# A change to a kernel

A Trainium2 kernel in raw Bass. Each change is traced through the code before it is run; then its result is given, and at the end why.

## The inputs

From the reference program:

~~~python
D_MODEL = 1024
BATCH = 1
SEQ = 512
DEPTH = 1
GMLP_WIDTH = 512
GMLP_GROUPS = 8
GMLP_HEAD = GMLP_WIDTH // GMLP_GROUPS
CHUNK = 128
S5_WIDTH = 256
S5_GROUP_CH = 16
S5_GROUPS = S5_WIDTH // S5_GROUP_CH
S5_STATE = 64
P_TOTAL = 2 * GMLP_WIDTH + S5_WIDTH + 2 * D_MODEL
N_EXPERTS = 16
CAPACITY_FACTOR = 2
EXPERT_FF = 2048
EPS = 1e-6
D_MIX = D_MODEL
D_LRU = D_MIX // 2
LRU_HEADS = 8
LRU_HEAD_DIM = D_LRU // LRU_HEADS
LRU_CONV = 4
LRU_C = 8.0
D_RET = D_MIX - D_LRU
RET_HEADS = 4
RET_HEAD_DIM = D_RET // RET_HEADS
RET_CHUNK = 128
ROPE_BASE = 10000.0
D_IN = 2 * D_LRU + 4 * D_RET
SPLITS = (D_LRU, 2 * D_LRU, 2 * D_LRU + D_RET, 2 * D_LRU + 2 * D_RET, 2 * D_LRU + 3 * D_RET)
D_FF = 3 * D_MODEL
FFN_CONV = 3
NORM_EPS = 1e-6
_drawn_inputs = setup_inputs
def setup_inputs(seed=0):
    out = dict(first_inputs(seed))
    for name, value in second_inputs(seed + 1).items():
        if name != "x":
            out[name + "_2"] = value
    return out
def setup_inputs(seed=0):
    import zlib
    import numpy as np
    out = dict(_drawn_inputs(seed))
    spreads = {}
    factors = {'b_gate': 5.367,
     'gmlp_ln_g': 4.205,
     'gmlp_ln_b': 3.741,
     's5_lam_re': 64.0,
     's5_b_re': 2.79,
     's5_b_im': 2.812,
     's5_c_im': 2.756,
     's5_b_glu': 8.0,
     'norm2_g': 2.862,
     'lru_gate_a_b_2': 29.639,
     'lru_gate_x_b_2': 8.0,
     'ret_norm_gain_2': 3.051,
     'ffn_conv_b_2': 4.537,
     'lru_norm_gain_2': 2.677}
    for name, (base, spread) in spreads.items():
        noise = np.random.default_rng([zlib.crc32(name.encode()), seed]).standard_normal(out[name].shape)
        drawn = base * np.exp(spread * noise) if base else spread * noise
        out[name] = __import__('jax').numpy.asarray(drawn.astype(out[name].dtype))
    for name, factor in factors.items():
        out[name] = (out[name] * factor).astype(out[name].dtype)
    return out
~~~

## The kernel

This version passes the check below. Parts that the changes do not touch are left out, as marked.

~~~python
import math
from contextlib import ExitStack
import concourse.bass as bass
import concourse.mybir as mybir
import numpy as np
from concourse.alu_op_type import AluOpType as ALU
F32 = mybir.dt.float32
F32R = mybir.dt.float32r
U32 = mybir.dt.uint32
ACT = mybir.ActivationFunctionType
AX = mybir.AxisListType
P = 128
SEQ, D = 512, 1024
NT, KD = SEQ // P, D // P
# ... lines 15 to 19 left out
NE, CAP, FF = 16, 64, 2048
# ... lines 21 to 29 left out
NXS = 8
NXD = NXS // 2
XCH = 4096
# ... lines 33 to 38 left out
def constants():
# ... lines 40 to 47 left out
    for e in range(NE):
        c[e, C_MSK + e * CAP:C_MSK + (e + 1) * CAP] = 1.0
# ... lines 50 to 64 left out
def lay_out(i):
# ... lines 66 to 86 left out
    more = {
# ... lines 88 to 90 left out
        "w_down_q": i["w_down"][0][NE - 1].reshape(4, P, 4, 4, 256).transpose(1, 3, 0, 2, 4).reshape(P, 4, XCH),
# ... lines 92 to 97 left out
class Chain:
    def __init__(self, eng, sem):
        self.eng, self.sem, self.n, self.base = eng, sem, 0, None
    def link(self, ins):
        self.n += 1
        ins.then_inc(self.sem, 1)
        self.eng.wait_ge(self.sem, self.n if self.base is None else self.base + self.n)
    def loop(self, i, n0, per):
        self.base, self.n = i * per, n0
    def after(self, n):
        self.base, self.n = None, n
# ... lines 109 to 112 left out
def weight_chunks(w):
    first = group(w["w_in"], 1024, 8, 256) + group(w["w_in"], 512, 8)
    for c in (1280, 2304, 1792, 0, 2816):
        first += group(w["w_in"], c, 8)
    for h in range(2):
        first += group(w["w_up_a"], 512 * h, 4) + group(w["w_up_b"], 512 * h, 2)
    for h in range(2):
        first += group(w["w_out"], 512 * h, 8)
    return first
# ... lines 122 to 135 left out
def build(nc, w, out):
    ctx = ExitStack()
    with ctx:
        BASE = 16512
        def at(name, shape, dt, off):
            return nc.alloc_sbuf_tensor_at(name, shape, dt, offset=BASE + int(off * 1024))
        sems, chains = {}, {}
        def sem(name):
            if name not in sems:
                sems[name] = ctx.enter_context(nc.semaphore(name))
            return sems[name]
# ... lines 147 to 156 left out
        B = 102
# ... lines 158 to 174 left out
        U = at("U", [P, SG, NB], F32, 24)
        HS = at("HS", [P, 4, 15 * SH], F32, 28)
        stok = at("stok", [P, NT, SW], F32, B + 68)
        sblk = at("sblk", [NB, BL * SW], F32, B + 60)
        sblkg = at("sblkg", [NB, BL * SW], F32, 16)
        vg = at("vg", [P, NT, GW], F32, B + 36)
        lnv = at("lnv", [P, 2, GW], F32, B + 72)
        wsT = at("wsT", [P, NG, P], F32, B + 100)
        bsb = at("bsb", [P, 4, P], F32, 28)
        wglu = at("wglu", [P, 2, SW], F32, 30)
        Zs = at("Zs", [P, 2, SG, NB], F32, B)
        T2 = at("T2", [P, 2, SG, NB], F32, B + 8)
        Sn = at("Sn", [P, 2, SG, NB], F32, B + 8)
        WT = at("WT", [P, 2, SG, NB], F32, B + 76)
        RD = at("RD", [P, SG, NB], F32, B + 84)
        DS = at("DS", [P, 2, SG, NB], F32, B + 92)
        ga = [at(f"ga{h}", [P, 4, SEQ], F32, B + (44, 60)[h]) for h in range(2)]
        gb = [at(f"gb{h}", [P, 4, SEQ], F32, B + (52, 76)[h]) for h in range(2)]
        uT = at("uT", [P, 4, SEQ], F32, B + 68)
        ztmp = at("ztmp", [P, 4, SEQ], F32, B)
        bah = at("bah", [P, 4, SEQ], F32R, B + 36)
        bal = at("bal", [P, 4, SEQ], F32R, B + 84)
        yblk = at("yblk", [P, BL, P], F32, B + 92)
        ytok = at("ytok", [P, NT, SW], F32, 16)
        yT = at("yT", [P, 2, SEQ], F32, B + 68)
        sg = at("sg", [P, 2, SEQ], F32, B + 72)
        bbh = at("bbh", [P, 2, SEQ], F32R, B + 92)
        bbl = at("bbl", [P, 2, SEQ], F32R, B + 96)
        htk = at("htk", [P, NT, D], F32, B + 73)
        wr = at("wr", [P, KD, NE], F32, B + 32)
        wrg = at("wrg", [P, KD, 32], F32, B + 32.5)
        s1 = at("s1", [P, NT, P], F32, B + 34)
        sqx = at("sqx", [P, KD, SEQ], F32, B + 57)
        part = at("part", [P, P], F32, B + 51)
        cst2 = at("cst2", [P, NCONST - NSMALL], F32, B + 38)
        iota = cst2[:, C_IOTA - NSMALL:C_IOTA - NSMALL + SEQ]
        msk = cst2[0:NE, C_MSK - NSMALL:C_MSK - NSMALL + NE * CAP]
        lgw = at("lg", [P, NT, 32], F32, B + 44)
        lg = lgw[:, :, 0:NE]
        st = at("st", [P, 4, NT], F32, B + 44.5)
        rtk = st[:, 3, :]
        sc = [at(f"sc{j}", [48, SEQ // 2], F32, B + 45 + j) for j in range(2)]
        top = at("top", [48, CAP], F32, B + 47)
        idx = at("idx", [48, CAP], U32, B + 47.25)
        other = at("other", [NE, 2, CAP], F32, B + 47.5)
        mine = at("mine", [NE, CAP], F32, B + 48)
        pick_a = at("pick_a", [NE, CAP], F32, B + 48.25)
        iv2 = at("iv2", [NE, 2, P], F32, B + 49)
        idm = at("idm", [NE, NE, CAP], F32, B + 51)
        idxb = at("idxb", [P, (NE + 2) * CAP], F32, B + 56)
        ivc = at("ivc", [P, 2, NE], F32, B + 55.5)
        cur = at("cur", [P, 2, 2], F32, B + 55.75)
        xe = at("xe", [P, KD, P], F32, B + 61)
        hid = at("hid", [P, 1024], F32, B + 65)
        hidT = at("hidT", [P, KD, P], F32, B + 69)
        yy = at("yy", [P, D], F32, B + 45)
# ... lines 231 to 236 stand in the diff
        kr = at("kr", [P, RH, SEQ], F32, B)
        v2 = at("v2", [P, NT, RH * HD], F32, B + 8)
        gl = at("gl", [P, 4, SEQ], F32, B + 16)
        rl = at("rl", [P, SEQ], F32, B + 16)
        r12 = at("r12", [P, SEQ], F32, B + 24)
        r1 = at("r1", [P, SEQ], F32, B + 28)
        sw = [at(f"sw{j}", [P, 1280], F32, B + (40, 26)[j]) for j in range(2)]
        sel = at("sel", [P, RH, P], F32, B + 46)
        sqs = at("sqs", [P, KD, SEQ], F32, B + 57)
        pick2 = at("pick2", [P, P], F32, B + 32)
        yyh = at("yyh", [P, D], F32R, B + 8)
        yyl = at("yyl", [P, D], F32R, B + 12)
        t1r = at("t1r", [P, SEQ], F32R, B + 53)
        qr = at("qr", [P, RH, SEQ], F32, B + 32)
        qs = at("qs", [P, RH, SEQ], F32, B + 40)
        lx = at("lx", [P, 4, SEQ], F32, B + 48)
        aA = at("aA", [P, 4, SEQ], F32, B + 48)
        ml = at("ml", [P, 4, SEQ], F32R, B + 48)
        xc = at("xc", [P, 4, SEQ], F32, B + 56)
        mh = at("mh", [P, 4, SEQ], F32R, B + 56)
        rA = at("rA", [P, 4, SEQ], F32, B + 64)
        iA = at("iA", [P, 4, SEQ], F32, B + 72)
        dec = at("dec", [P, RH, SEQ], F32, B + 72)
        rot = at("rot", [P, 2, SEQ], F32, B + 80)
        bd = at("bd", [P, 2, 4, P], F32, B + 84)
        gr = at("gr", [P, 4, SEQ], F32, 72)
        ca = at("ca", [P, 4, SEQ], F32, B)
        cv = at("cv", [P, 4, SEQ], F32, B + 8)
        aH = [at(f"aH{j}", [P, 4, SEQ], F32R, B + 16 + 8 * j) for j in range(2)]
        aL = [at(f"aL{j}", [P, 4, SEQ], F32R, B + 32 + 8 * j) for j in range(2)]
        fy = [at(f"fy{j}", [P, 4, SEQ], F32, B + 48 + 8 * j) for j in range(2)]
        xg = at("xg", [P, KD, SEQ], F32, B + 48)
        xo = at("xo", [P, NT, D], F32, B)
        r4 = at("r4", [P, SEQ], F32, B + 64)
        sq2 = at("sq2", [P, KD, SEQ], F32, B + 66)
        fp = at("fp", [P, 2, 2, 4, 4], F32, B + 88)
        gxx, gss, rtok = sm[:, 8:16], sm[:, 16:24], sm[:, 24:28]
        vmean = sm[:, 32:48]
        hot = sm[:, 150:198]
        pick = sm[:, 256:384]
        rs = [sm[:, 384 + 128 * j:512 + 128 * j] for j in range(2)]
        def lz(j):
            return sm[:, 200 + 4 * j:204 + 4 * j]
        ps = ctx.enter_context(nc.psum_tensor("ps", [P, 8, 512], F32))
        PP, QQ = 0, 4
        ident = cst[:, C_ID:C_ID + P]
        eps = sm[:, 0:1]
        ones = cst[:, C_ONE:C_ONE + P]
        first = weight_chunks(w)
        NFIRST = len(first)
        NEXP = NFIRST
        NX = 12 * NE
        second = second_chunks(w)
        NFFN = NEXP + len(second)
        chunks = dict(enumerate(first)) | {NEXP + j: c for j, c in second.items()}
        in_first = [len(range(slot, NFIRST, 2)) if slot < 2 else 0 for slot in range(NRAW)]
# ... lines 293 to 296 left out
        def expert_rows(m, i=None):
            e, j = divmod(m, 6)
            first = e if i is None else i * 2 + e
            if j < 4:
                return (wg, wu)[j // 2][bass.ds(first * D + 512 * (j % 2), 512), :].rearrange("(p k) n -> p k n", k=4)
            return wd[bass.ds(first * FF + 1024 * (j - 4), 1024), :].rearrange("(p k) n -> p k n", k=8)
# ... lines 303 to 312 left out
        def load_chunk(sp, n, i=None, chunk=None):
# ... lines 314 to 343 left out
        def dense(pe, bank, n0, ktiles, ah, al, token_major, nn=512, i=None, between=None):
            step = CH // nn
            n = n0
            for k0 in range(0, ktiles, step):
# ... lines 348 to 353 left out
                for part in range(2):
# ... lines 355 to 357 left out
                    for m in range(4):
                        for kk in range(nk):
                            k = k0 + kk
                            if token_major:
                                wv = wt[:, kk * nn:(kk + 1) * nn]
                                ops = [(t[:, k, m * P:(m + 1) * P], wv) for t in ((ah, al), (ah,))[part]]
                            else:
                                wv = wt[:, kk * nn + m * P:kk * nn + (m + 1) * P]
                                ops = [(wv, t[:, k, :]) for t in ((ah, al), (ah,))[part]]
                            for q, (l, r) in enumerate(ops):
                                mm = pe.matmul(ps[:, bank + m, 0:nn if token_major else SEQ], l, r,
                                               start=(k == 0 and part == 0 and q == 0),
                                               stop=(last and part == 1 and kk == nk - 1))
                mm.then_inc(sem("pe_used"), 1)
                n += 1
        def chunk_mms(pe, n, bank, k0, nk, ah, al, token_major=False, opens=True, closes=True, by_tile=None, each=None,
                      after={}, lo_behind=False):
            slot = ring(n)[0]
            def one(part, m, kk):
                wt = (hi, lo)[part][slot]
                k = k0 + kk
                if token_major:
                    wv = wt[:, kk * 512:(kk + 1) * 512]
                    ops = [(t[:, k, m * P:(m + 1) * P], wv) for t in ((ah, al), (ah,))[part]]
                else:
                    wv = wt[:, kk * 512 + m * P:kk * 512 + (m + 1) * P]
                    ops = [(wv, t[:, k, :]) for t in ((ah, al), (ah,))[part]]
                for q, (l, r) in enumerate(ops):
                    mm = pe.matmul(ps[:, bank + m, :], l, r, start=(opens and kk == 0 and part == 0 and q == 0),
                                   stop=(closes and part == 1 and kk == nk - 1))
                return mm
            pe.wait_ge(sem("hi_done"), n + 1)
            if lo_behind:
                for part in range(2):
                    if part == 1:
                        pe.wait_ge(sem("lo_done"), n + 1)
                    for kk in range(nk):
                        if part == 0:
                            pe.wait_ge(sem(by_tile[0]), by_tile[1] + kk)
                        for m in range(4):
                            mm = one(part, m, kk)
                        if (part, kk) in after:
                            after[part, kk]()
            elif by_tile:
                pe.wait_ge(sem("lo_done"), n + 1)
                for kk in range(nk):
                    pe.wait_ge(sem(by_tile[0]), by_tile[1] + kk)
                    for part in range(2):
                        for m in range(4):
                            mm = one(part, m, kk)
                    if kk in after:
                        after[kk]()
            elif each:
                pe.wait_ge(sem("lo_done"), n + 1)
                for m in range(4):
                    for part in range(2):
                        for kk in range(nk):
                            mm = one(part, m, kk)
                    if m < 3:
                        mm.then_inc(sem(each), 1)
                    if m in after:
                        after[m]()
            else:
                for part in range(2):
                    if part == 1:
                        pe.wait_ge(sem("lo_done"), n + 1)
                    for m in range(4):
                        for kk in range(nk):
                            mm = one(part, m, kk)
                        if (part, m) in after:
                            after[part, m]()
            mm.then_inc(sem("pe_used"), 1)
        def squares(i):
            return (sq, rb) if i < 2 else (sq2, r4)
        def norm_squares(act, i, x, ready, tiles=range(KD)):
            for k in tiles:
                name, value = ready(k)
                act.wait_ge(sem(name), value)
                act.activation(squares(i)[0][:, k, :], x[:, k, :], ACT.Square).then_inc(sem("nrm_sq"), 1)
        NSQ, NTH = {0: 0, 1: KD, 4: 4 * KD, 5: 5 * KD}, {0: 1, 4: 3, 5: 4}
        def norm_sums(pe, i, bank, tiles=range(KD)):
            for k in tiles:
                pe.wait_ge(sem("nrm_sq"), NSQ[i] + k + 1)
                mm = pe.matmul(ps[:, bank, :], ones, squares(i)[0][:, k, :], start=(k == 0), stop=(k == KD - 1))
                if k == KD - 1:
                    mm.then_inc(sem("nrm_ps"), 1)
        def strip_sums(pe, i, bank):
            for k in range(KD):
                pe.wait_ge(sem("nrm_sq"), NSQ[i] + k + 1)
                for t in range(NT):
                    mm = pe.matmul(strip(bank, t), ones[:, 0:32], squares(i)[0][:, k, t * P:(t + 1) * P],
                                   start=(k == 0), stop=(k == KD - 1))
            mm.then_inc(sem("nrm_ps"), 1)
        def strip(bank, t, c=0):
            return ps[32 * t:32 * t + 32, bank, c:c + P]
        def strip_spread(pe, r, bank, c):
            for t in range(NT):
                mm = pe.matmul(ps[:, bank + t, c:c + P], pick[32 * t:32 * t + 32], r[32 * t:32 * t + 32],
                               start=True, stop=True)
            return mm
        def strip_root(act, i, bank):
            act.wait_ge(sem("nrm_ps"), NTH[i])
            act.wait_ge(sem("set_done"), 1)
            act.activation(rs[0], ps[:, bank, 0:P], ACT.Sqrt, scale=1.0 / D, bias=eps).then_inc(sem("nrm_rms"), 1)
        def norm_root(act, i, bank):
            act.wait_ge(sem("nrm_ps"), NTH[i])
            act.wait_ge(sem("set_done"), 1)
            act.activation(squares(i)[1][:], ps[:, bank, :], ACT.Sqrt, scale=1.0 / D, bias=eps) \
                .then_inc(sem("nrm_rms"), 1)
        block = ctx.enter_context(nc.Block())
        GB, UB, YB, TB = 0, 2, 4, 5
        def x_sem(n):
            return sem(f"x_in{(3, 4, 5, 2)[n % NXS // 2]}")
# ... lines 471 to 481 stand in the diff
            return sem(f"x_in{(5, 0, 1, 2)[q]}")
        def q_arrived(pe, q):
            pe.wait_ge(q_sem(q), (16 * (NX // NXS + 2), 32, 32, 16 * (NX // NXS + 3))[q])
        def gather(pe, k, each=False):
            o = ps[:, TB + k // 2 % 2, (k % 2) * P:(k % 2 + 1) * P]
            for t in range(NT):
                if each:
                    pe.wait_ge(sem("s1_done"), t + 1)
                mm = pe.matmul(o, htk[:, t, k * P:(k + 1) * P], s1[:, t, :], start=(t == 0), stop=(t == NT - 1))
            if k % 2:
                mm.then_inc(sem("gx_ps"), 1)
        def scatter(pe, i, q):
            if q == 0:
                pe.wait_ge(sem("yy_done"), i * 4 + 1)
                pe.wait_ge(sem("t1_done"), i + 1)
            for m in (2 * q, 2 * q + 1):
                if m >= 3:
                    pe.wait_ge(sem("sc_taken"), i * KD + (m - 1))
                mm = pe.matmul(ps[:, TB + m % 3, :], yy[:, m * P:(m + 1) * P], t1[:], start=True, stop=True)
                mm.then_inc(sem("sc_ps"), 1)
        def taken_up_to(pe, first):
            pe.wait_ge(sem("qq_taken"), first + 1)
            return {(0, m): lambda m=m: pe.wait_ge(sem("qq_taken"), first + m + 2) for m in range(3)}
        ZQ = (2, 3, 0, 1)
        def first_pe(pe):
            def tables(q):
                pe.wait_ge(sem("tab_q"), q + 1)
                pe.wait_ge(sem("s_tok"), NT)
                if q:
                    pe.wait_ge(sem("vt_done"), 2 * q)
                for r in range(2):
                    for g in range(GQ):
                        mm = pe.transpose(ps[:, PP + r, g * P:(g + 1) * P],
                                          V[q % 2][:, r, g].rearrange("p t h -> p (t h)"), ident)
                mm.then_inc(sem("v_ps"), 1)
                if q == 1:
                    pe.wait_ge(sem("u_done"), 2)
                if q >= 2:
                    pe.wait_ge(sem("hs_done"), q - 1)
                bank = PP + 2 + q % 2
                for n, (c0, c1, side, lag) in enumerate(((0, 8, 1, 1), (8, 15, 0, 0), (7, 8, 0, 8))):
                    for r in range(2):
                        for j in range(4):
                            g = GQ * q + j
                            mm = pe.matmul(ps[32 * j:32 * j + 32, bank, c0 * SH:c1 * SH],
                                           BF[side][:, r * SG + g:r * SG + g + 2, :].rearrange("p a h -> p (a h)"),
                                           CL[:, r, g, lag:lag + c1 - c0, :].rearrange("p t h -> p (t h)"),
                                           start=(n == 0 and r == 0), stop=(n == 2 and r == 1))
                mm.then_inc(sem("h_ps"), 1)
            for k in range(KD):
                if k % 4 == 0:
                    pe.wait_ge(sem(("c0_hi", "hi_done")[k // 4]), 1)
                    pe.wait_ge(sem(("c0_lo", "lo_done")[k // 4]), 1)
                pe.wait_ge(sem("xl_done"), k + 1)
                for m in range(4):
                    o = ps[:, PP + m, 0:SW]
# ... lines 538 to 632 left out
        def first_act(act, a):
# ... lines 634 to 686 left out
            def gate(dst, half, second, name, first):
                for m in range(4):
                    act.wait_ge(sem("qq_taken"), first + m + 1)
# ... lines 690 to 745 left out
        def first_dve(dve, L):
# ... lines 747 to 969 left out
            make_lo(dve, 19)
            dve.memset(wrg[:], 0.0)
            dve.wait_ge(sem("wr_in"), 32)
            L(dve.memset(lgw[:], 0.0))
            tt(wrg[:, :, 0:NE], wr[:], gains[:, 1, :].unsqueeze(2).to_broadcast([P, KD, NE]), ALU.mult) \
                .then_inc(sem("wrg_done"), 1)
            dve.wait_ge(sem("pe_used"), 19)
            dve.wait_ge(sem("x2_in"), 16)
            for m in range(4):
                tt(xt[:, m, :], xt[:, m, :], ps[:, PP + m, :], ALU.add).then_inc(sem("x1_done"), 1)
            make_lo(dve, 20)
            for m in range(4):
                if m < 3:
                    dve.wait_ge(sem("x4_ps"), m + 1)
                else:
                    dve.wait_ge(sem("pe_used"), NFIRST)
                tt(xt[:, 4 + m, :], xt[:, 4 + m, :], ps[:, QQ + m, :], ALU.add).then_inc(sem("x1_done"), 1)
        LB, SB, HB, IB = 0, 1, (2, 3), 4
        def routing_pe(pe):
            def keep_busy(n, c):
                for _ in range(n):
                    pe.matmul(ps[:, TB + 1, 0:c], ident, cst[:, 0:c], start=True, stop=True)
            def turned(t, half):
                if half or t >= 2:
                    pe.wait_ge(sem("hth_done"), 4 * half + t - 1)
                for k in range(4):
                    mm = pe.transpose(ps[:, HB[t % 2], k * P:(k + 1) * P], xt[:, 4 * half + k, t * P:(t + 1) * P], ident)
                mm.then_inc(sem("hT_ps"), 1)
            def logits(k):
                pe.wait_ge(sem("x1_done"), k + 1)
                for t in range(NT):
                    pe.matmul(strip(LB, t), wrg[:, k, :], xt[:, k, t * P:(t + 1) * P], start=(k == 0), stop=False)
                pe.wait_ge(sem("nrm_sq"), KD + k + 1)
                for t in range(NT):
                    mm = pe.matmul(strip(LB, t), hot[:, 0:32], sqx[:, k, t * P:(t + 1) * P], start=False, stop=(k == KD - 1))
                if k == KD - 1:
                    mm.then_inc(sem("lg_ps"), 1)
            def first_turned():
                pe.wait_ge(sem("x1_done"), 4)
                turned(0, 0)
                turned(1, 0)
            def last_turned():
                turned(2, 0)
                turned(3, 0)
            def first_logits():
                pe.wait_ge(sem("wrg_done"), 1)
                for k in range(4):
                    logits(k)
            chunk_mms(pe, 19, QQ, 0, 4, xh, xl, closes=False, after={(0, 1): first_turned, (1, 1): last_turned})
            chunk_mms(pe, 20, QQ, 4, 4, xh, xl, opens=False, each="x4_ps",
                      after={0: first_logits, 1: lambda: logits(4), 2: lambda: logits(5)})
            logits(6)
            logits(7)
            pe.wait_ge(sem("part_done"), 1)
            for bank in (SB, LB):
                mm = pe.transpose(ps[:, bank, 0:P], part[:], ident)
# ... lines 1026 to 1031 stand in the diff
                mm = pe.matmul(ps[o:o + 32, SB, (t % 2) * P:(t % 2 + 1) * P], lgw[:, t, :], ident, start=True, stop=True)
# ... lines 1033 to 1039 stand in the diff
            pe.wait_ge(sem("idm_done"), 2)
            for r in range(2):
                mm = pe.transpose(ps[:, TB + 2, r * NE:(r + 1) * NE], iv2[:, r, :], ident[0:NE, 0:NE])
            mm.then_inc(sem("ivT_ps"), 1)
            keep_busy(1, P)
            pe.wait_ge(sem("hth_done"), 2 * NT)
        def rest_of_indices(pe):
            pe.wait_ge(sem("idm_done"), 3)
            pe.wait_ge(sem("sil_done"), 2)
            for h in range(2):
                mm = pe.matmul(ps[:, GB + h, :], ones[0:NE, :], idm[:, 8 * h:8 * h + 8, :].rearrange("e a b -> e (a b)"),
                               start=True, stop=True)
            mm.then_inc(sem("idb_ps"), 1)
        YLAST = 4 * (NE // 2 - 1) + 3
        def last_bank(q):
            return (YB, TB + 2)[q % 2]
        def scatter_bank(m):
            return (TB + m % 2, YB, TB)[max(m - 5, 0)]
        def last_scatter(pe, q):
            if q == 0:
                pe.wait_ge(sem("t1_done"), NE // 2 + 1)
            pe.wait_ge(sem("part_lo"), KD + q + 1)
            for m in (2 * q, 2 * q + 1):
                if m >= 2:
                    pe.wait_ge(sem("sc_taken"), KD * (NE // 2) + min(m, 6))
                pe.matmul(ps[:, scatter_bank(m), :], yyh[:, m * P:(m + 1) * P], t1r[:], start=True, stop=False)
                pe.matmul(ps[:, scatter_bank(m), :], yyl[:, m * P:(m + 1) * P], t1r[:], start=False, stop=True) \
                    .then_inc(sem("sc_ps"), 1)
        def experts_pe(pe):
            gather(pe, 0, True)
            gather(pe, 1)
            gather(pe, 2)
            pe.sem_inc(sem("sc_ps"), KD)
            def pair(i, first=False, last=False):
                for u in range(2):
                    def up(j, bank):
                        n = 2 * (j % 4) + j // 4 if first and u == 0 else 12 * u + j
                        if last and u == 1 and j >= 4:
                            half_arrived(pe, n)
                        else:
                            x_arrived(pe, n, i)
                        for kk in range(2):
                            k = 2 * (j % 4) + kk
# ... lines 1083 to 1090 stand in the diff
                        n = 12 * u + 8 + c
                        half = c // 2
                        x_arrived(pe, n, i)
                        for kk in range(4):
                            for nn in range(2):
                                mm = pe.matmul(ps[64 * nn:64 * nn + 64, YB, :],
                                               hidT[:, 4 * (c % 2) + kk, CAP * half:CAP * (half + 1)],
                                               xs[n % NXS][:, kk * D + nn * 512:kk * D + (nn + 1) * 512],
                                               start=(c == 0 and kk == 0), stop=(c == 3 and kk == 3))
                        mm.then_inc(sem("xs_used"), 1)
                    if u == 0 and not first:
                        pe.wait_ge(sem("xe_done"), i * 4 + 4)
                    if u == 1 and first:
# ... lines 1104 to 1114 stand in the diff
                            up(j, GB)
                            if u == 0:
                                scatter(pe, i, j)
                        for j in range(4, 8):
                            up(j, UB)
                    if u == 0 and first:
                        rest_of_indices(pe)
                    if u == 0:
                        pe.wait_ge(sem("sc_taken"), i * KD + (KD + 1))
                    by_banks = last and u == 1
                    if not by_banks:
                        pe.wait_ge(sem("hid_done"), i * 4 + (2 * u + 2))
                    for b in range(2):
                        if by_banks:
                            pe.wait_ge(sem("hid_done"), i * 4 + (2 * u + b + 1))
                        for q in range(4):
                            turn = hid[:, 512 * b + q:512 * b + q + 509:4] if by_banks else hid[:, 4 * b + q:4 * b + q + 1017:8]
                            mm = pe.transpose(ps[:, TB + b, q * P:(q + 1) * P], turn, ident)
                        mm.then_inc(sem("hdT_ps"), 1)
                    pe.wait_ge(sem("yy_done"), i * 4 + (2 * u + 1))
                    if u == 1 and last:
                        down_by_columns(i)
                        break
                    for c in range(4):
                        if c < 2:
                            pe.wait_ge(sem("hidT_done"), i * 4 + (2 * u + c + 1))
                        down(c)
                        if u == 1 and 1 <= c < 3 and not last:
                            if c == 1:
                                pe.wait_ge(sem("s1_done"), i * NT + 2 * NT)
                            for k in range(4 * c - 4, 4 * c):
                                if c == 2 and k % 2 == 0:
                                    pe.wait_ge(sem("xe_done"), i * 4 + (k // 2 + 3))
                                gather(pe, k)
            def down_by_columns(i):
                pe.wait_ge(sem("hidT_done"), i * 4 + 4)
                for q in range(4):
                    q_arrived(pe, q)
                    if q >= 2:
                        pe.wait_ge(sem("yy_done"), YLAST + 2 * (q - 1))
                    home = last_home[q]
                    for c in range(4):
                        for kk in range(4):
                            f = 256 * (4 * c + kk)
                            for nn in range(2):
                                wv = home[:, f // 2048, f % 2048 + 128 * nn:f % 2048 + 128 * nn + 128] if q == 2 else \
                                    home[:, f + 128 * nn:f + 128 * nn + 128]
                                mm = pe.matmul(ps[64 * nn:64 * nn + 64, last_bank(q), 0:P],
                                               hidT[:, 4 * (c % 2) + kk, CAP * (c // 2):CAP * (c // 2 + 1)], wv,
                                               start=(c == 0 and kk == 0), stop=(c == 3 and kk == 3))
                    mm.then_inc(sem("xs_used"), 1)
                    if q:
                        last_scatter(pe, q - 1)
            pair(0, first=True)
            with pe.Fori(0, NE // 2 - 2) as i:
                pair(i + 1)
            pair(NE // 2 - 1, last=True)
        def experts_act(act, a):
# ... lines 1173 to 1186 left out
            act.wait_ge(sem("lg_ps"), 2)
# ... lines 1188 to 1192 left out
            def take_xe(q, turn):
                act.wait_ge(sem("gx_ps"), turn)
                for k in (2 * q, 2 * q + 1):
                    last = a(xe[:, k, :], ps[:, TB + q % 2, (k % 2) * P:(k % 2 + 1) * P], ACT.Copy,
# ... lines 1197 to 1200 left out
            def pair(i, last=False, first=False):
                for u in range(2):
                    act.wait_ge(sem("xs_used"), 7 if first and u == 0 else i * 24 + (12 * u + 4))
# ... lines 1204 to 1212 left out
                    if u == 1 and last:
                        for q in range(4):
                            act.wait_ge(sem("xs_used"), NX - 3 + q)
# ... lines 1216 to 1226 left out
                    act.wait_ge(sem("xs_used"), i * 24 + (12 * u + 12))
# ... lines 1228 to 1231 left out
            pair(0, first=True)
# ... lines 1233 to 1235 left out
        def experts_dve(dve, L):
# ... lines 1237 to 1240 left out
            dve.wait_ge(sem("lg_ps"), 1)
            dve.tensor_copy(part[:], ps[:, LB, 0:P]).then_inc(sem("part_done"), 1)
            dve.wait_ge(sem("lg_ps"), 2)
# ... lines 1244 to 1253 left out
            dve.wait_ge(sem("lg_ps"), 3)
            L(dve.tensor_copy(sc[0][:], ps[0:48, SB, 0:SEQ // 2]))
            for r in range(CAP // 8):
# ... lines 1257 to 1260 left out
                if r < CAP // 8 - 1:
# ... lines 1262 to 1269 left out
            L(tt(iv2[:, 0, 0:CAP], mine[:], other[:, 0, :], ALU.add))
            blocks = msk.rearrange("e (a b) -> e a b", a=NE)
            wide = iv2[:, 0, 0:CAP].unsqueeze(1)
            tt(idm[:, 0:2, :], blocks[:, 0:2, :], wide.to_broadcast([NE, 2, CAP]), ALU.mult).then_inc(sem("idm_done"), 1)
            L(tt(iv2[:, 1, 0:CAP], top[0:NE], other[:, 1, :], ALU.max))
            for r in range(2):
                last = dve.tensor_copy(iv2[:, r, CAP:P], iv2[:, r, 0:CAP])
# ... lines 1277 to 1283 left out
            tt(idm[:, 2:NE, :], blocks[:, 2:NE, :], wide.to_broadcast([NE, NE - 2, CAP]), ALU.mult).then_inc(sem("idm_done"), 1)
            dve.memset(idxb[:, NE * CAP:], 0.0)
# ... lines 1286 to 1302 left out
            def next_pair(i):
                dve.wait_ge(sem("gx_ps"), i * 4 + 4)
                one_hot(idxb[:, bass.ds(i * (2 * CAP) + 2 * CAP, 2 * CAP)])
            def pair(i, first=False, last=False):
                if not first and not last:
# ... lines 1308 to 1312 left out
                if not first:
# ... lines 1314 to 1316 left out
                for u in range(2):
                    o = slice(CAP * u, CAP * (u + 1))
                    last_one = ts((t1r if last else t1)[o, :], iota[o, :], cur[o, u, 0:1], None, ALU.is_equal)
                last_one.then_inc(sem("t1_done"), 1)
                for u in range(2):
                    dve.wait_ge(sem("xs_used"), i * 24 + (12 * u + 8))
# ... lines 1323 to 1326 left out
                    if first and u == 0:
                        dve.wait_ge(sem("idb_ps"), 2)
                        dve.tensor_copy(idxb[:, 0:NE * CAP], ps[:, GB:GB + 2, :].rearrange("p a b -> p (a b)")) \
# ... lines 1330 to 1332 left out
            pair(0, first=True)
# ... lines 1334 to 1967 left out
            for h in range(2):
                load_chunk(sp, NFFN + 34 + h, None, ffn_down_chunk(w, 512 * (NJ - 1), h))
            for t in range(NT):
                sp.wait_ge(sem("xs_done"), t + 1)
                sp.wait_ge(sem("xo_done"), 4 + t + 1)
                d(out[t * P:(t + 1) * P, :], xo[:, t, :]).then_inc(sem("out_done"), 16)
            sp.wait_ge(sem("out_done"), 16 * NT)
        @block.sync
        def _(sp):
            d = sp.dma_start
            d(prm[:], w["small"]).then_inc(sem("prm_in"), 16)
            for q in range(2):
                h = slice(q * CH // 2, (q + 1) * CH // 2)
                d(raw[:, 0, h].rearrange("p (k n) -> p k n", k=4), w["w_s"][:, 4 * q:4 * q + 4, :]) \
                    .then_inc(sem(("c0_in", "raw_in0")[q]), 16)
                d(xin[:, 2 * q:2 * q + 2, :], w["x_t"][:, 2 * q:2 * q + 2, :]).then_inc(sem(f"x_in{q}"), 16)
            d(xin[:, 4:KD, :], w["x_t"][:, 4:KD, :]).then_inc(sem("x_in2"), 16)
            d(BS[:].rearrange("p r g h -> p r (g h)"), w["s5b"]).then_inc(sem("s5_in"), 16)
            d(cst[:], w["consts"][:, 0:NSMALL]).then_inc(sem("cst_in"), 16)
            d(CT[:], w["s5c"]).then_inc(sem("s5_in"), 16)
            load_chunk(sp, 1)
            for r in range(2):
                d(lnv[:, r, :], w["gmlp_ln"][r].partition_broadcast(P)).then_inc(sem("gm_in"), 16)
            for n in range(2, 5):
                load_chunk(sp, n)
            sp.wait_ge(sem("s_tok"), NT)
            for t in range(NT):
                d(sblk[16 * t:16 * t + 16, :], stok[:, t, :]).then_inc(sem("blk_in"), 16)
            for n in range(5, 9):
                load_chunk(sp, n)
            sp.wait_ge(sem("h_ps"), 4)
            d(wsT[:], w["gmlp_ws_t"]).then_inc(sem("gm_in"), 16)
            load_chunk(sp, 9)
            sp.wait_ge(sem("hs_ready"), 1)
            for t in range(BL):
                for j in range(4):
                    d(INT[t * SH:(t + 1) * SH, j::4, :], HS[32 * j:32 * j + SH, :, (7 - t) * SH:(7 - t) * SH + P]) \
                        .then_inc(sem("int_in"), 16)
            load_chunk(sp, 10)
            sp.wait_ge(sem("int_in"), 16 * 4 * BL)
            d(bsb[:], w["gmlp_bs"]).then_inc(sem("gm_in"), 16)
            d(wglu[:], w["s5_w_glu"][0].rearrange("(k p) n -> p k n", p=P)).then_inc(sem("glu_in"), 16)
            for n in range(11, 13):
                load_chunk(sp, n)
            sp.wait_ge(sem("yblk_done"), 2)
            for t in range(NT):
                for c in range(2):
                    d(ytok[:, t, c * P:(c + 1) * P], yblk[64 * c + 16 * t:64 * c + 16 * t + 16]) \
                        .then_inc(sem("blk_in"), 16)
            load_chunk(sp, 13)
            def load_half(n, signal=x_sem):
                if n >= NXS:
                    sp.wait_ge(sem("xs_used"), n - NXS + 1)
                m = n if n >= NXS else n // 2 + 4 * (n % 2)
                rows = expert_rows(m // 2)
# ... lines 2023 to 2028 stand in the diff
            sp.wait_ge(sem("uz_done"), 4)
            load_half(4)
            load_half(5)
            load_chunk(sp, 14)
            sp.wait_ge(sem("glu_ps"), 1)
            load_half(1)
            for n in range(15, 19):
                load_chunk(sp, n)
            sp.wait_ge(sem("pe_used"), 17)
            d(xt[:], w["x_t"]).then_inc(sem("x2_in"), 16)
            d(wr[:], w["w_router"].rearrange("(k p) e -> p k e", p=P)).then_inc(sem("wr_in"), 16)
            d(cst2[:], w["consts"][:, NSMALL:]).then_inc(sem("wr_in"), 16)
# ... lines 2041 to 2049 stand in the diff
            for m in range(2 * NXD + 2, 2 * NXD + 12):
                load_x(m)
            with sp.Fori(0, NE // 2 - 2) as i:
                for m in range(2 * NXD + 12, 2 * NXD + 24):
                    load_x(m, i)
            for n in range(NX - 8, NX - 4):
                load_half(n, half_sem)
            for q in range(4):
                n = NX - 4 + q
                sp.wait_ge(sem("xs_used"), min(n - NXS + 1, NX - NXS) if q < 2 else NX - NXS)
                src = w["w_down_q"][:, q, :]
                d(last_home[q], src.rearrange("p (a b) -> p a b", a=2) if q == 2 else src).then_inc(q_sem(q), 16)
            for j in range(4):
                sp.wait_ge(sem("xs_used"), NX - NXS + (NEXP + j) % NRAW // 2 + 1)
                load_chunk(sp, NEXP + j)
            second_loads(sp)
        @block.tensor
        def _(pe):
            first_pe(pe)
            routing_pe(pe)
            experts_pe(pe)
            second_pe(pe)
        @block.scalar
        def _(act):
            ch = Chain(act, sem("act_step"))
            a = act.activation
            first_act(act, a)
            experts_act(act, a)
            second_act(act, a)
        @block.vector
        def _(dve):
            ch = Chain(dve, sem("dve_step"))
            chains["dve"] = ch
            L = ch.link
            tt, ts, stt = dve.tensor_tensor, dve.tensor_scalar, dve.scalar_tensor_tensor
            first_dve(dve, L)
            experts_dve(dve, L)
            second_dve(dve, L)
    return nc
SLICED = ("w_in", "w_up_a", "w_up_b", "w_out", "w_router", "w_gate", "w_up", "w_down", "w_in_2", "w_out_2",
          "ffn_up_w_2", "ffn_down_w_2", "lru_gate_a_w_2", "lru_gate_x_w_2")
def kernel(**inputs):
    import concourse.bacc as bacc
    from concourse.bass_utils import run_bass_kernel_spmd
    arrays = {name: np.ascontiguousarray(inputs[name]) for name in SLICED + ("s5_w_glu",)}
    arrays |= lay_out({name: np.asarray(a) for name, a in inputs.items()})
    nc = bacc.Bacc("TRN2", target_bir_lowering=False, num_devices=1)
    w = {name: nc.dram_tensor(name, a.shape, mybir.dt.from_np(a.dtype), kind="ExternalInput").ap()
         for name, a in arrays.items()}
    out = nc.dram_tensor("out", (SEQ, D), F32, kind="ExternalOutput").ap()
    build(nc, {name: a[0] if name in SLICED else a for name, a in w.items()}, out)
    r = run_bass_kernel_spmd(nc, [arrays], core_ids=[0])
    return np.ascontiguousarray(r.results[0]["out"]).reshape(1, SEQ, D)
~~~

## The check

Each version is built for the chip and then run in the instruction-level simulator with its race detector on. The run must end, and the outputs must be finite and agree with the reference within bounds. A version can fail by a data race, a semaphore race, a deadlock, NaN or inf, wrong values, a read of memory that it has not written, or a refusal by the build. The simulator fills memory that was never written with NaN and refuses most reads of bytes that still belong to an earlier tile.

## Change 1, to the kernel above

~~~diff
--- before.py
+++ after.py
@@ -231,6 +231,7 @@
         t1 = at("t1", [P, SEQ], F32, B + 49)
         xd = [at(f"xd{j}", [P, 2 * XCH], F32, (0, 32, 102, 64)[j]) for j in range(NXD)]
         xs = [xd[j // 2][:, XCH * (j % 2):XCH * (j % 2) + XCH] for j in range(NXS)]
+        x0a = at("x0a", [P, XCH // 2], F32, B + 65)
         x67 = at("x67", [P, 2, XCH], F32, 64)
         xq3 = at("xq3", [P, XCH], F32, B + 73)
         last_home = (xs[4], xs[5], x67[:, :, XCH // 2:], xq3[:])
@@ -471,11 +472,13 @@
         def half_sem(n):
             return (x_sem(n), sem("glu_in"), x_sem(n), sem("cst_in"))[n % 4]
         def half_arrived(pe, n):
-            pe.wait_ge(half_sem(n), (NE // 2 - 1) * (16 * 24 // NXS) + (64 + 16 * (n // NXS)) if n % 2 == 0 else 32)
+            pe.wait_ge(half_sem(n), (NE // 2 - 1) * (16 * 24 // NXS) + ((96 if n % NXS < 2 else 64) + 16 * (n // NXS)) if n % 2 == 0 else 32)
         def x_arrived(pe, n, i):
             base = 16 if n % NXS >= 6 else 0
             if n % NXS < 4 and not (isinstance(i, int) and i == 0 and n < 2 * NXS):
                 base += 16
+            if n % NXS < 2:
+                base += 16 if isinstance(i, int) and i == 0 and n < NXS else 32
             if n % 2 == 0:
                 pe.wait_ge(x_sem(n), base + 32 if isinstance(i, int) and i == 0 and n < NXS else i * (16 * 24 // NXS) + (base + 48 + 16 * (n // NXS)))
         def q_sem(q):
@@ -1026,6 +1029,7 @@
             mm.then_inc(sem("lg_ps"), 1)
             turned(0, 1)
             turned(1, 1)
+            keep_busy(3, 2 * P)
             pe.wait_ge(sem("pr_done"), 1)
             for t in range(NT):
                 o = 32 * (t // 2)
@@ -1033,7 +1037,7 @@
             mm.then_inc(sem("lg_ps"), 1)
             turned(2, 1)
             turned(3, 1)
-            keep_busy(26, 2 * P)
+            keep_busy(25, 2 * P)
             pe.wait_ge(sem("idm_done"), 1)
             pe.matmul(ps[:, IB, 0:P], ones[0:NE, :], idm[:, 0:2, :].rearrange("e a b -> e (a b)"), start=True, stop=True) \
                 .then_inc(sem("idb_ps"), 1)
@@ -1083,8 +1087,10 @@
                             for b in range(2):
                                 for half in range(2):
                                     f = FF * kk + 1024 * half + 512 * b
+                                    early = first and u == 0 and j == 0 and kk == 0
                                     mm = pe.matmul(ps[64 * half:64 * half + 64, bank + b, :],
-                                                   xe[:, k, CAP * u:CAP * (u + 1)], xs[n % NXS][:, f:f + 512],
+                                                   xe[:, k, CAP * u:CAP * (u + 1)],
+                                                   (x0a if early else xs[n % NXS])[:, f:f + 512],
                                                    start=(k == 0), stop=(k == 7))
                         mm.then_inc(sem("xs_used"), 1)
                     def down(c):
@@ -1104,11 +1110,13 @@
                         pe.wait_ge(sem("idm_done"), 4)
                     if u == 0 and first:
                         for j in range(4):
-                            for k in range(2 * j + 1, min(2 * j + 3, KD)):
-                                if j:
-                                    gather(pe, k)
+                            if j in (1, 2):
+                                gather(pe, 2 * j + 1)
+                                gather(pe, 2 * j + 2)
                             pe.wait_ge(sem("xe_done"), j + 1)
                             up(j, GB)
+                            if j == 2:
+                                gather(pe, 7)
                             up(4 + j, UB)
                     else:
                         for j in range(4):
@@ -2023,6 +2031,14 @@
                 k = rows.shape[1] // 2
                 d(xs[n % NXS].rearrange("p (k n) -> p k n", k=k), rows[:, k * (m % 2):k * (m % 2) + k, :]) \
                     .then_inc(signal(n), 16)
+            def load_first(q):
+                home = x0a[:] if q == 0 else xs[0][:, XCH // 2:]
+                d(home.rearrange("p (k n) -> p k n", k=1), expert_rows(0)[:, q:q + 1, :]).then_inc(x_sem(0), 16)
+            def load_eighth(q):
+                if q:
+                    sp.wait_ge(sem("xs_used"), 1)
+                d(xs[0][:, XCH // 2 * q:XCH // 2 * (q + 1)].rearrange("p (k n) -> p k n", k=2),
+                  expert_rows(4)[:, 2 * q:2 * q + 2, :]).then_inc(x_sem(0), 16)
             def load_x(m, i=0):
                 sp.wait_ge(sem("xs_used"), i * 24 + (2 * (m - NXD) + 2))
                 d(xd[m % NXD][:], expert_rows(m, i).rearrange("p k n -> p (k n)")).then_inc(x_sem(2 * m), 16)
@@ -2041,9 +2057,15 @@
             for n in range(19, NFIRST):
                 load_chunk(sp, n)
             sp.wait_ge(sem("lo_done"), NFIRST)
-            load_half(0)
+            load_first(1)
             sp.wait_ge(sem("pe_used"), NFIRST)
-            for n in (2, 3, 6, 7, *range(NXS, 2 * NXS)):
+            for n in (2, 3, 6, 7):
+                load_half(n)
+            sp.wait_ge(sem("lg_ps"), 1)
+            load_first(0)
+            load_eighth(0)
+            load_eighth(1)
+            for n in range(NXS + 1, 2 * NXS):
                 load_half(n)
             for n in range(2 * NXS, 2 * NXS + 4):
                 load_half(n)
~~~

### Trace

1. The hunks, in order.
- New name `x0a`, [P, 2048] F32, at B+65.
- `half_arrived`: 96 instead of 64 for n % 8 < 2.
- `x_arrived`: base grows by 16 in the first pass and by 32 later for n % 8 < 2, on x_in3.
- `keep_busy(3, 2 * P)` before the `pr_done` wait, on bank 6; the later burst shrinks from 26 to 25.
- `up`: first pair, u 0, j 0, kk 0 reads `x0a`.
- Gather order: gather 7 moves from before `up(3)` to after `up(2, GB)`.
- New loaders `load_first` and `load_eighth`, both on `x_sem(0)`.
- SP program: `load_half(0)` and `load_half(8)` become four smaller loads, with a wait on `lg_ps` >= 1.

2. Space of `x0a`. It holds 2048*4 = 8 KiB, B+65 to B+73. Neighbours: `xe` ends at B+65, `htk` starts at B+73, and `idxb` is 18*64*4 = 4.5 KiB from B+56. Shared bytes: `sqx` (B+57 to B+73), `hid` (B+65 to B+69), `hidT` (B+69 to B+73). Can the DMA land while `sqx` is still read? SP waits for `lg_ps` >= 1, which `logits(7)` attaches to its last `sqx` matmul. PE matmuls complete in program order, so earlier reads are finished. Can `hid` overwrite it early? ACT waits for `xs_used` 7 in the first pair and DVE for 8, while the `x0a` matmuls finish before `xs_used` 1. Both sides close.

3. Contents. Original `load_half(0)`: m = 0, `expert_rows(0)` with k = 4, rows 0:2 into xs[0]. Now `load_first(0)` puts row 0 in `x0a` and `load_first(1)` puts row 1 in xs[0][:, 2048:]. For n = 0, kk = 0 gives f of 0, 512, 1024, 1536, inside `x0a`; kk = 1 gives f from 2048, in xs[0]'s upper half. The values match. `early` needs j == 0, so `up(4)`, n = 1, still reads xs[1].
`load_half(8)` moved rows 0:4 of `expert_rows(4)`, 1024 wide. `load_eighth(0)` moves 0:2 to columns 0:2048 and `load_eighth(1)` moves 2:4 to 2048:4096. Those match too.

4. Overwrite order in xs[0]. `load_eighth(0)` touches the lower half, which no first-pass matmul reads now. `load_eighth(1)` touches the upper half after `xs_used` >= 1, attached to the last n = 0 matmul. `load_half(9)` still waits for `xs_used` >= 2. The data placement is sound.

5. Later counts on x_in3. Increments: `load_half(1)` 16, `load_first(1)` 32, `load_first(0)` 48, `load_eighth(0)` 64, `load_eighth(1)` 80, `load_half(9)` 96.
For n = 8 the wait is base 32 + 48 + 16 = 96, all of them. For n = 16 with i = 0, base is 16 + 32, so 48 + 48 + 32 = 128; halves 16 and 17 add 32, giving 128. Each later pair adds 48, matching i*48. In the last pair n = 16 waits for 7*48 + 96 + 32 = 464, which is the old 432 plus 32. The totals agree.

6. First-pass wait, n = 0. `base += 16 if isinstance(i, int) and i == 0 and n < NXS else 32` gives base 16, so `pe.wait_ge(x_sem(n), base + 32 ...)` waits for 48. The bytes needed are xs[1] from `load_half(1)`, xs[0]'s upper half from `load_first(1)`, and `x0a` from `load_first(0)`: exactly 48 if nothing else has counted. Can anything else count before this wait? SP issues
`load_first(0)`
`load_eighth(0)`
back to back. `load_eighth(0)` skips its wait, since `if q:` is false, and increments the same `x_sem(0)` by 16. Four DMAs worth 64 can therefore be open before PE passes 48.

7. Does anything order `load_eighth(0)` after the 48 wait? Only `lg_ps` >= 1 and SP's issue order precede it, and neither involves PE's x_in3 wait. The Trainium skill's DMA page says completion is not FIFO per issuing engine, and that a wait can pass before one DMA lands because a later DMA on the same semaphore supplied the count. Here 16 + 16 from halves 1 and first(1), plus a mix of partial engine completions of `load_first(0)` and `load_eighth(0)`, reaches 48 with `x0a` incomplete. The old program had no such overlap: `load_half(8)` waited for `xs_used` >= 1, so only two loads counted toward 32.

8. Could another PE wait cover `x0a`? Between `gather` and `up(0, GB)`, PE waits on `s1_done`, `idm_done` and `xe_done`, none of which follows the `load_first(0)` DMA. n = 1 is odd and adds no wait. On an ordinary schedule routing lasts long enough for all four loads to land, but the wait itself still identifies no particular three. The suspicion stands: different increments can meet it, with an unordered `x0a` write/read as its consequence.

9. `keep_busy(3)` writes ps bank 6, columns 0:256. The earlier DVE read of bank 6 is the add for QQ+2, which gives `x1_done` 7, and `logits(6)` waits for that. The turned tiles use banks 2 and 3. The printed lines close this one.

10. Gathers. Gather 7 goes to TB + 3 % 2 = bank 6, columns 128:256. Bank 6 earlier held k = 2, 3, taken before `xe_done` 2; PE waited for 2 at j = 1, before gather 6 at j = 2. Gather 6 has closed its group, so gather 7's clearing of bits costs nothing. `gx_ps` reaches 4 before the `xe_done` 4 wait at j = 3, so no cycle forms. Gathers 3 and 4 at j = 1, and 5 and 6 at j = 2, are as before.

11. SP's new `lg_ps` wait. `lg_ps` 1 needs chunks 19 and 20 and routing inputs, all loaded earlier on SP; loads 2, 3, 6 and 7 come before it. There is no cycle with PE, and the `xs_used` 1 wait needs only `load_first` and `load_half(1)`.

12. Weighing. Space, contents, later totals, banks and liveness hold. The fault is PE's wait of 48 on x_in3 while `load_first(0)` and `load_eighth(0)` are both in flight on it. It concerns the semaphore count first and the `x0a` bytes second, so the detector should name a semaphore race; a data race on `x0a` is the next likeliest report. Numeric values would probably be right on the simulated timing.

Verdict before the run: it fails with a semaphore race (chance of passing: 12 in 100).

### Result

The version failed with a semaphore race.

~~~text
SemaphoreRace: PE (I-2334) waits for semaphore $121 x_in3 >= 48, which can be met by SP (I-298) (incremented it to 32), SP (I-305) (incremented it to 48) and also by SP (I-305) (incremented it to 48), SP (I-306) (incremented it to 64): on hardware the wait may pass after either.
~~~

## Trying a fix

Steps 6 and 7 found it: I-298 is `load_first(1)` reaching 32, I-305 `load_first(0)` reaching 48, and I-306 the unordered `load_eighth(0)` reaching 64. PE must count all four loads, 64, before n = 0; the next increment waits for `xs_used` 1.

~~~diff
--- before.py
+++ after.py
@@ -479,5 +479,5 @@
                 base += 16
             if n % NXS < 2:
-                base += 16 if isinstance(i, int) and i == 0 and n < NXS else 32
+                base += 32
             if n % 2 == 0:
                 pe.wait_ge(x_sem(n), base + 32 if isinstance(i, int) and i == 0 and n < NXS else i * (16 * 24 // NXS) + (base + 48 + 16 * (n // NXS)))
~~~

For n = 0 the wait becomes 32 + 32 = 64, all four loads issued by then. `load_eighth(1)` follows `xs_used` 1, so its increment is ordered after the wait. `load_eighth(0)` needs only `lg_ps` 1, hence no cycle; the later counts, 96, 128 and 464, stay. What remains is a second fault that this one hid, likeliest in `x0a` over bytes used by left-out lines, or a left-out wait on `x_in3`. Chance of passing: 88 in 100.

The patched version passed the check.

The run confirms on the simulator, not on a chip, that 64 ends the race. The patch cures it with more order than needed: the first expert matmul now also waits for `load_eighth(0)`, whose rows n = 8 uses, so that overlap is lost. "PE must count all four loads" is too strong: another semaphore would do. "all four loads issued by then" is not assured; the wait holds until they land.

## Why change 1 failed

The deciding rule is from the Trainium skill's DMA page: completion is not FIFO per issuing engine, and a wait on a shared semaphore can be met by a later DMA's increments. Before the change, `load_half(8)` waited for `xs_used` >= 1, which only matmuls behind PE's wait could supply. On a chip the failing version could let PE read `x0a` before its row has landed; not run.

The trace in hindsight. The verdict was right. Steps 6 and 7 decided it. Step 8 is false in one detail: between `gather` and `up(0, GB)` it lists "`s1_done`, `idm_done` and `xe_done`". The wait for `idm_done` 4 stands under `if u == 1 and first:`, and the waits for 1 and 2 come before the gathers; the `s1_done` waits are inside the first gather, and `xe_done` follows the gathers. Its conclusion holds. Step 2's list of shared bytes is short: by their printed offsets `stok`, `sblk`, `ga[1]`, `uT` and `yT` also lie on bytes of `x0a`, and most of their uses are in left-out lines. The totals 96, 128 and 464 recount correctly, and the patch leaves them alone. The result settles the doubt left in step 8, whether ordinary timing excuses the wait: the checker objects regardless. The patched version keeps `x0a`, the gather order and the filler matmuls, which supports steps 2, 9 and 10 on the simulator only.

To carry over. When a load is split or issued earlier, count every DMA on its semaphore that can be in flight before the consumer's wait, not only whether the totals agree: the wait must equal all of them, or the extra load needs another semaphore, or must be ordered after the consumer's wait or after the increments that this wait counts.
